# A change to a kernel

A Trainium2 kernel in Tile. Each change is traced through the code before it is run; then its result is given, and at the end why.

## The inputs

From the reference program:

~~~python
D_MODEL = 1024
BATCH = 1
SEQ = 512
DEPTH = 1
GRID_W = 64
PLE_DIM = 256
ATT_HEADS = 8
ATT_KV_HEADS = 2
HEAD_DIM = 128
Q_BLOCK = 128
ROPE_THETA = 10000.0
DN_HEADS = 8
DN_DK = 128
DN_DV = 128
CONV_K = 5
CHUNK = 64
EPS = 1e-6
ATT_W = ATT_HEADS * HEAD_DIM
KV_W = ATT_KV_HEADS * HEAD_DIM
DN_KW = DN_HEADS * DN_DK
DN_VW = DN_HEADS * DN_DV
IN_SIZES = (ATT_W, KV_W, KV_W, ATT_W,
            DN_KW, DN_KW, DN_VW, 2 * DN_HEADS, 2 * DN_HEADS, DN_VW,
            D_MODEL, D_MODEL)
IN_W = ATT_W + 2 * KV_W + ATT_W + 2 * DN_KW + DN_VW + 4 * DN_HEADS + DN_VW + 2 * D_MODEL
CTX_LEN = 256
GLA_HEADS = 4
GLA_DK = 64
GLA_DV = 128
GLA_WIDTH = GLA_HEADS * GLA_DV
GATE_RANK = 16
GATE_NORMALIZER = 16.0
POOL_WINDOWS = (2, 4, 8, 16)
POOL_GROUP = 128
POOL_WIDTH = POOL_GROUP * len(POOL_WINDOWS)
MIX_WIDTH = GLA_WIDTH + POOL_WIDTH
Q_COLS = GLA_HEADS * GLA_DK
K_COLS = GLA_HEADS * GLA_DK
V_COLS = GLA_WIDTH
G_COLS = GLA_WIDTH
A_COLS = 2 * GATE_RANK
OFF_K = Q_COLS
def setup_inputs(seed=0):
    out = dict(first_inputs(seed))
    for name, value in second_inputs(seed + 1).items():
        if name != "x":
            out[name + "_2"] = value
    return out
def setup_inputs(seed=0):
    import zlib
    import numpy as np
    out = dict(_drawn_inputs(seed))
    spreads = {}
    factors = {'q_norm': 7.639,
     'k_norm': 8.0,
     'ple_norm': 3.0,
     'norm1_g_2': 3.633,
     'b_decay_2': 3.991,
     'gla_norm_g_2': 23.201,
     'pool_scale_2': 15.747,
     'dn_norm': 5.037,
     'norm_post': 3.817,
     'norm2_g_2': 8.0}
    for name, (base, spread) in spreads.items():
        noise = np.random.default_rng([zlib.crc32(name.encode()), seed]).standard_normal(out[name].shape)
        drawn = base * np.exp(spread * noise) if base else spread * noise
        out[name] = __import__('jax').numpy.asarray(drawn.astype(out[name].dtype))
    for name, factor in factors.items():
        out[name] = (out[name] * factor).astype(out[name].dtype)
    return out
~~~

## The kernel

This version passes the check below. Parts that the changes do not touch are left out, as marked.

~~~python
import math
from contextlib import ExitStack
import numpy as np
import concourse.bass as bass
import concourse.tile as tile
from concourse import mybir
F32 = mybir.dt.float32
F32R = mybir.dt.float32r
I32 = mybir.dt.int32
AF = mybir.ActivationFunctionType
OP = mybir.AluOpType
AX = mybir.AxisListType
PSUM = bass.MemoryType.PSUM
DRAM = bass.MemoryType.DRAM
S, D, P = 512, 1024, 128
NT, NK = S // P, D // P
EPS = 1e-6
BIG = 1.0e30
def _consts():
    t = np.arange(P)
    f = np.float32
    blocks = {}
# ... lines 23 to 31 left out
    same = (t[:, None] // 64) == (t[None, :] // 64)
# ... lines 33 to 57 left out
        at = 0
# ... lines 59 to 64 left out
CONSTS, COFF = _consts()
class Kernel:
    def __init__(self, tc, A, dbg=None):
        self.tc, self.nc, self.A, self.dbg = tc, tc.nc, A, dbg
        self.uid = 0
    def nm(self, s):
        self.uid += 1
        return f"{s}_{self.uid}"
    def sb(self, pool, shape, tag, dt=F32, bufs=None):
        kw = {} if bufs is None else {"bufs": bufs}
        return pool.tile(shape, dt, tag=tag, name=self.nm(tag), **kw)
    def bank(self, tag="mm"):
        if tag == "mm":
            self.nm_ += 1
            tag = self.mmtags[self.nm_ % len(self.mmtags)]
        return (self.ps if tag in ("mm", "mx", "tp") else self.ps2).tile([P, 512], F32, tag=tag, name=self.nm("ps" + tag), bufs=self.psb[tag])
    def split(self, src, pool, shape, tag, lo_eng=None, scale=None, hi_eng=None, bufs=None):
        nc = self.nc
        hi = self.sb(pool, shape, tag + "h", F32R, bufs)
        lo = self.sb(pool, shape, tag + "l", F32R, bufs)
        nc.scalar.activation(hi, src, AF.Copy)
        self.last_lo = (lo_eng or nc.vector).tensor_tensor(lo, src, hi.bitcast(F32), op=OP.subtract)
        return hi, lo
    def load_w(self, view, c0, n, kt=NK, lo="v"):
        nc = self.nc
        hi = self.wp.tile([P, NK, 256], F32R, tag="wh", name=self.nm("wh"), bufs=self.whb)
        lo_t = self.wp.tile([P, NK, 256], F32R, tag="wl", name=self.nm("wl"), bufs=self.whb)
        for k in range(0, kt, 4):
            ks = slice(k, min(k + 4, kt))
            raw = self.wp.tile([P, 4, 256], F32, tag="wr", name=self.nm("wr"), bufs=self.wrb)
            r = raw[:, :ks.stop - k, :n]
            self.last_w = nc.sync.dma_start(r, view[:, ks, c0:c0 + n])
            nc.scalar.activation(hi[:, ks, :n], r, AF.Copy)
            eng = nc.gpsimd if lo == "m" and (k or self.lo_pool) else nc.vector
            eng.tensor_tensor(lo_t[:, ks, :n], r, hi[:, ks, :n].bitcast(F32), op=OP.subtract)
        if self.side:
            with self.tc.issue_after(self.last_w.ins):
                for _ in range(self.rate):
                    next(self.side, None)
        return hi, lo_t
    def mm3(self, out, terms):
        nc = self.nc
        n = 3 * len(terms)
        i = 0
        for ah, al, bh, bl in terms:
            for x, y in ((ah, bh), (ah, bl), (al, bh)):
                nc.tensor.matmul(out, x, y, start=i == 0, stop=i == n - 1)
                i += 1
    def proj_T(self, w, j, xs, m=128, kt=NK):
        ps = self.bank()
        c = slice(j * P, j * P + m)
        self.mm3(ps[:m, :], [(w[0][:, k, c], w[1][:, k, c], xs[k][0], xs[k][1]) for k in range(kt)])
        return ps
    def proj_tok(self, out, w, xs, t, n=256, kt=NK, ks=None):
        c = slice(t * P, (t + 1) * P)
        self.mm3(out, [(xs[k][0][:, c], xs[k][1][:, c], w[0][:, k, :n], w[1][:, k, :n]) for k in ks or range(kt)])
    def cst(self, name):
        part, o, n = COFF[name]
        return self.ct[part][:, o:o + n]
    def vcol(self, name, k=0, n=1):
        return self.vc[:, self.vcols[name] + k:self.vcols[name] + k + n]
    def bcast_row(self, pool, ap, n, tag):
        t = self.sb(pool, [P, n], tag)
        self.nc.sync.dma_start(t, bass.AP(tensor=ap.tensor, offset=ap.offset, ap=[[0, P], [1, n]]))
        return t
    def tok_stats(self, out, src, scale=1.0):
        junk = self.sb(self.jp, [P, 1024], "junk", mybir.dt.bfloat16)
        w = src.shape[-1]
        self.nc.scalar.activation(junk[:, :w], src, AF.Square, accum_out=out, scale=scale)
    def rpow(self, out, src, mul, p):
        nc = self.nc
        n = src.shape[-1]
        tmp = self.sb(self.jp, [P, 64], "rp", bufs=2)
        nc.vector.tensor_scalar(tmp[:, :n], src, mul, EPS, op0=OP.mult, op1=OP.add)
        self.last_pow = nc.gpsimd.tensor_tensor(out, tmp[:, :n], (self.chalf if p > 0 else self.cmhalf)[:, :n], op=OP.pow)
    def load_cst(self, part):
        n = CONSTS[part].shape[1]
        t = self.sb(self.cp, [P, n] if part == "cst" else [P, CONSTS["cst2"].shape[1]], "cst" if part == "cst" else "csth")
        self.nc.sync.dma_start(t[:, :n], self.A[part])
        self.ct[part] = t
    def setup(self, cp):
        nc, A = self.nc, self.A
        self.xs = []
        def load_x(t):
            xt = self.sb(self.xp, [P, D], "x0", bufs=4)
            nc.sync.dma_start(xt, A["x"][0, t * P:(t + 1) * P, :])
            self.xs.append(xt)
        load_x(0)
        load_x(1)
        self.chalf = cp.tile([P, 64], F32, name="chalf")
        self.cmhalf = cp.tile([P, 64], F32, name="cmhalf")
        nc.gpsimd.memset(self.chalf, 0.5)
        nc.gpsimd.memset(self.cmhalf, -0.5)
        rows = self.sb(self.wp, [P, S], "gth", bufs=2)[:, :P]
        self.vcols = {}
        n = 0
        for name, cnt in (("norm_pre", 8), ("dn_norm", 1), ("norm1_g_2", 8), ("norm2_g_2", 8), ("gla_norm_g_2", 1), ("pool_scale_2", 4)):
            src = A[name]
            (nc.scalar if n < 24 else nc.sync).dma_start(rows[n:n + cnt], src[0].rearrange("(r c) -> r c", c=P))
            self.vcols[name] = n
            n += cnt
        load_x(2)
        load_x(3)
        self.ct = {}
        for part in ("cst", "cst1"):
            self.load_cst(part)
        ps = self.bank("tp")
        nc.tensor.transpose(ps[:, :n], rows[:n, :], self.cst("ident")[:n, :n])
        self.vc = cp.tile([P, P], F32, name="vcols")
        nc.vector.tensor_copy(self.vc[:, :n], ps[:, :n])
        self.dnw = cp.tile([P, 1], F32, name="dnw")
        nc.vector.tensor_scalar(self.dnw, self.vcol("dn_norm"), 0.5, None, op0=OP.mult)
        rows2 = self.sb(self.wp, [P, S], "gth", bufs=2)[:, :P]
        nc.sync.dma_start(rows2[:120], A["conv_w"][0].rearrange("j (r c) -> (j r) c", c=P))
        ps = self.bank("tp")
        nc.tensor.transpose(ps[:, :120], rows2[:120, :], self.cst("ident")[:120, :120])
        self.cw = cp.tile([P, 5, 24], F32, name="cw")
        nc.vector.tensor_scalar(self.cw, ps[:, :120].rearrange("p (j r) -> p j r", j=5), 0.5, None, op0=OP.mult)
    def phase0(self):
        nc, A = self.nc, self.A
        xs = self.xs
        ss = self.sb(self.cp, [P, NT], "ss0")
        r = self.sb(self.cp, [P, NT], "r0")
        for t in range(NT):
            c = slice(t, t + 1)
# ... lines 190 to 193 left out
        for k in range(NK):
            ps = self.bank("tp")
            for t in range(NT):
                nc.tensor.transpose(ps[:, t * P:(t + 1) * P], xs[t][:, k * P:(k + 1) * P], self.cst("ident"))
            w = self.vcol("norm_pre", k)
            hi = self.sb(self.hp, [P, S], f"hTh{k}", F32R)
            lo = self.sb(self.hp, [P, S], f"hTl{k}", F32R)
            nc.scalar.activation(hi, ps, AF.Copy, scale=w)
            nc.vector.scalar_tensor_tensor(lo, ps, w, hi.bitcast(F32), op0=OP.mult, op1=OP.subtract)
            self.hT.append((hi, lo))
    def dn_gates(self):
        nc, A = self.nc, self.A
        cp = self.dc
        w = self.load_w(self.w_in, 5632, 32)
        ps = self.proj_T(w, 0, self.hT, m=32)
        bdT = self.sb(self.wp, [32, S], "gth", bufs=2)
        nc.scalar.activation(bdT, ps[:32], AF.Copy)
        ps = self.bank("tp")
        for t in range(NT):
            nc.tensor.transpose(ps[:, t * 32:t * 32 + 32], bdT[:, t * P:(t + 1) * P], self.cst("ident")[:32, :32])
        bd = self.sb(cp, [P, NT, 2, 16], "bd")
        nc.vector.tensor_copy(bd, ps[:, :128].rearrange("p (t a b) -> p t a b", t=NT, a=2))
        self.beta = self.sb(cp, [P, NT, 16], "beta")
        nc.scalar.activation(self.beta, bd[:, :, 0], AF.Tanh, scale=0.5)
        nc.vector.tensor_scalar(self.beta, self.beta, 0.5, 0.5, op0=OP.mult, op1=OP.add)
        al = self.bcast_row(cp, A["a_log"], 16, "al")
        dtb = self.bcast_row(cp, A["dt_bias"], 16, "dtb")
        ce = self.sb(cp, [P, 64], "ce")
        nc.gpsimd.memset(ce, math.e)
        ea = self.sb(cp, [P, 16], "ea")
        with self.tc.issue_after(self.last_pow.ins):
            nc.gpsimd.tensor_tensor(ea, ce[:, :16], al, op=OP.pow)
        z = self.sb(cp, [P, NT, 16], "z")
# ... lines 227 to 254 left out
        self.grow = self.dp.tile([64, P], F32, name="grow")
        nc.sync.dma_start(self.grow, gT)
    def softplus_tail(self, z, ce):
        nc = self.nc
# ... lines 259 to 286 left out
        th = self.sb(self.qp, [P, S], "cv_t", bufs=2)
        nc.scalar.activation(th, y, AF.Tanh)
        v = lambda x: x.rearrange("p (t e) -> p t e", t=NT)
        nc.vector.scalar_tensor_tensor(out, v(th), 1.0, v(y), op0=OP.add, op1=OP.mult)
    def turn4(self, src):
        ps = self.bank("tp")
        for t in range(NT):
            self.nc.tensor.transpose(ps[:, t * P:(t + 1) * P], src[:, t], self.cst("ident"))
        return ps
    def dn_pair(self, g):
        hd = [self.sb(self.qp, [P, NT, 6, P], "hd", bufs=3) for _ in range(2)]
        vT = [self.sb(self.qp, [P, NT, P], "vT", bufs=2) for _ in range(2)]
        for c0, ch, dst in ((3584, 8, [x[:, :, 0] for x in hd]), (2560, 0, [x[:, :, 1] for x in hd]), (4608, 16, vT)):
            w = self.load_w(self.w_in, c0 + g * 256, 256, lo="m")
            for j in range(2):
                self.conv_silu(self.proj_T(w, j, self.hT), ch + g * 2 + j, dst[j])
        for j in range(2):
            self.dn_head(g * 2 + j, hd[j], vT[j])
# ... lines 305 to 322 left out
        be = self.beta.rearrange("p t (d h) -> p t d h", d=2)[:, :, :, h]
        nc.vector.tensor_tensor(sc, be, rc[:, :, None].to_broadcast([P, NT, 2]), op=OP.mult)
        nc.vector.tensor_scalar(ns, sc, -1.0, None, op0=OP.mult)
        rows = self.sb(self.qp, [P, NT, 2, P], "rows", bufs=1)
        g0 = self.grow
        nc.sync.dma_start(rows, bass.AP(tensor=g0.tensor, offset=g0.offset + h * P, ap=[[0, P], [16 * P, NT], [8 * P, 2], [1, P]]))
# ... lines 329 to 354 left out
    def dn_solve(self, vp):
        nc = self.nc
        M = vp.tile([P, 64, 64], F32, name="slvM")
# ... lines 358 to 376 left out
    def xblk(self, x, d, b):
        return x.rearrange("g (i j) -> i g j", i=64)[:, d * 64 + b * 32:d * 64 + b * 32 + 32]
# ... lines 379 to 431 left out
    def scan_load(self, vp, g):
        nc = self.nc
        G = 2
        hd = {}
        early = self.scn0 if g % 2 == 0 else None
        def tiles(ts):
            for t in ts:
                hd[t] = self.sb(early or vp, [P, G, 6, P], "hdl", bufs=2 if early else 6)
                for i in range(G):
                    nc.sync.dma_start(hd[t][:, i], self.spill[g * G + i][:, t])
        tiles((0, 3))
        T = []
# ... lines 444 to 459 left out
    def sbank(self):
        self.nb += 1
        return self.bank(("dn", "mx", "dn", "ad")[self.nb % 4])
    def scan_step(self, vp, g, step, d):
        nc = self.nc
        G = 2
        hd, T, o, St, wrote = self.scn[g]
        r4 = lambda x: x[:, :G * P].rearrange("p (h e) -> p h e", h=G)
        H = slice(g * G, g * G + G)
# ... lines 469 to 476 left out
        if first:
            R = vt
        else:
# ... lines 480 to 482 left out
            R = self.sb(vp, [P, G, P], "R", bufs=4)
# ... lines 484 to 526 left out
    def scan_norm(self, vp, g):
        nc = self.nc
        G = 2
        o = self.scn.pop(g)[2]
        H = slice(g * G, g * G + G)
# ... lines 532 to 555 left out
        rows = {}
# ... lines 557 to 615 left out
    def att_q(self, g):
        nc = self.nc
        ss = self.sb(self.tp, [P, NT, 2], "ssaq", bufs=2)
        r = self.sb(self.tp, [P, NT, 2], "raq", bufs=2)
        w = self.load_w(self.w_in, g * 256, 256, lo="m")
        q = self.rope_pair(w, "q_norm", ss, lambda: [self.sb(self.ap, [P, 2, 2, P], tag, bufs=n) for tag, n in (("ra", 4), ("rb", 2))])
        fl = lambda x: x.rearrange("p a b -> p (a b)")
        nc.vector.tensor_scalar(r, ss, 1.0, EPS * P, op0=OP.mult, op1=OP.add)
        self.last_pow = nc.gpsimd.tensor_tensor(fl(r), fl(r), self.cmhalf[:, :8], op=OP.pow)
        return q, r
    def att_z(self, g):
        w = self.load_w(self.w_in, 1536 + g * 256, 256, lo="m")
        return [self.gate_silu(self.proj_T(w, j, self.hT), self.sb(self.ap, [P, S], "az", bufs=4)) for j in range(2)]
    def att_core(self, g, qr, us):
        chains = [self.att_head(g * 2 + j, j, qr, us[j]) for j in range(2)]
        while chains:
            chains = [c for c in chains if next(c, 1) is None]
    def att_head(self, h, j, qr, u):
        nc = self.nc
# ... lines 635 to 642 left out
        for t in range(NT):
# ... lines 644 to 647 left out
            red = nc.vector.tensor_reduce(mx[:, 0:1], sc, axis=AX.X, op=OP.max)
            if h == 1 and t == 1:
                self.first_q = red
            nc.vector.tensor_scalar(mx[:, 1:2], mx[:, 0:1], r[:, t, j:j + 1], -1.0, op0=OP.mult, op1=OP.mult)
# ... lines 652 to 663 left out
                nc.tensor.transpose(ps[:, t * P:(t + 1) * P], pts[t][:, kc * P:(kc + 1) * P], self.cst("ident"))
            ph, pl = self.split(ps, self.ap, [P, S], "pT", bufs=2)
            vc = slice((kc % 2) * 256 + (h // 4) * P, (kc % 2) * 256 + (h // 4) * P + P)
            vh, vl = self.vs[kc // 2]
            for a, b in ((vh, ph), (vh, pl), (vl, ph)):
                nc.tensor.matmul(o, a[:, vc], b, start=i == 0, stop=i == n - 1)
                i += 1
            yield
        nc.vector.scalar_tensor_tensor(u, o, 0.5, u, op0=OP.mult, op1=OP.mult)
        nc.sync.dma_start(self.ya_d[h], u)
    def gate_silu(self, ps, u=None):
        nc = self.nc
        th = self.sb(self.wp, [P, S], "gth", bufs=2)
        u = self.sb(self.wp, [P, S], "ty", bufs=2) if u is None else u
        nc.scalar.activation(th, ps, AF.Tanh, scale=0.5)
        nc.vector.scalar_tensor_tensor(u, th, 1.0, ps, op0=OP.add, op1=OP.mult)
        return u
    def gate_unit(self, c0, dst, g, silu):
        nc = self.nc
        w = self.load_w(self.w_in, c0 + g * 256, 256, lo="m")
        for j in range(2):
            ps = self.proj_T(w, j, self.hT)
            if silu:
                o = self.gate_silu(ps)
            else:
                o = self.sb(self.wp, [P, S], "gth", bufs=2)
                nc.scalar.activation(o, ps, AF.Tanh, scale=0.5)
            nc.sync.dma_start(dst[g * 2 + j], o)
    def mix_half(self, pool, gate_d, wname, xs, add_d=None, out_d=None):
        nc, A = self.nc, self.A
        out = []
        wv = A[wname][0].rearrange("(k p) c -> p k c", p=P)
        for g in range(4):
            wb = self.load_w(wv, g * 256, 256, lo="m")
            for j in range(2):
                c = g * 2 + j
                th = self.sb(pool, [P, S], "mth", bufs=2)
                nc.sync.dma_start(th, gate_d[c])
                y = self.proj_T(wb, j, xs)
                m = self.sb(self.wp, [P, S], "ty", bufs=2)
                nc.vector.scalar_tensor_tensor(m, th, 1.0, y, op0=OP.add, op1=OP.mult)
                if out_d is not None:
                    nc.sync.dma_start(out_d[c], m)
                else:
                    ad = self.sb(pool, [P, S], "mad", bufs=2)
                    nc.sync.dma_start(ad, add_d[c])
                    nc.gpsimd.tensor_tensor(m, m, ad, op=OP.add)
                    out.append(self.split(m, pool, [P, S], f"mx{c}"))
        return out
    def gemm_tok(self, view, xs, dst, evac, ncol=1024, kt=NK, c0=0):
        for g in range(ncol // 256):
            w = self.load_w(view, c0 + g * 256, 256, kt=kt)
            for tp in range(NT // 2):
                ps = self.bank()
                for i in range(2):
                    self.proj_tok(ps[:, i * 256:(i + 1) * 256], w, xs, tp * 2 + i, kt=kt)
                evac(ps.rearrange("p (t c) -> p t c", t=2), tp, slice(g * 256, g * 256 + 256))
    def resid(self, x, y, wb, out, scale):
        nc = self.nc
        ss = self.sb(self.cp, [P, NT], "rss", bufs=2)
        r = self.sb(self.cp, [P, NT], "rr", bufs=2)
        for t in range(NT):
            c = slice(t, t + 1)
            self.tok_stats(ss[:, c], y[:, t], scale=scale)
            self.rpow(r[:, c], ss[:, c], 1.0 / D, -0.5)
            if scale != 1.0:
                nc.vector.tensor_scalar(r[:, c], r[:, c], scale, None, op0=OP.mult)
            nc.vector.scalar_tensor_tensor(y[:, t], y[:, t], r[:, c], wb, op0=OP.mult, op1=OP.mult)
            nc.vector.tensor_tensor(out[:, t], x[:, t], y[:, t], op=OP.add)
    def turn_split(self, x, pool, tag):
        nc = self.nc
        out = []
        for k in range(NK):
            ps = self.bank("tp")
            for t in range(NT):
                nc.tensor.transpose(ps[:, t * P:(t + 1) * P], x[:, t, k * P:(k + 1) * P], self.cst("ident"))
            out.append(self.split(ps, pool, [P, S], f"{tag}{k}"))
        return out
    def ada(self, pl):
# ... lines 743 to 747 left out
        nc.tensor.transpose(ps[:, :16], cr, self.cst("ident")[:16, :16])
        th = self.sb(pl, [P, 16], "cth")
        sc = self.sb(pl, [P, NK, 2], "csil")
        nc.scalar.activation(th, ps[:, :16], AF.Tanh, scale=0.5)
        nc.vector.scalar_tensor_tensor(th, th, 1.0, ps[:, :16], op0=OP.add, op1=OP.mult)
        nc.vector.tensor_scalar(sc.rearrange("p k a -> p a k"), th.rearrange("p (a k) -> p a k", a=2), 0.5, None, op0=OP.mult)
        w = A["w_ada_2"][0].rearrange("(k p) c -> k p c", p=P)
        mod_d = self.dp.tile([2, 48 * P], F32, name="mod_d")
# ... lines 756 to 771 left out
        rows = self.sb(pl, [64, P], "mrows")
# ... lines 773 to 785 left out
        self.mod_d = mod_d
    def mod_row(self, pool, v, tag):
        return self.bcast_row(pool, self.mod_d[0, v * D:(v + 1) * D], D, tag)
    def norm_mod_T(self, x, nt, which, pool, tag, npool=None):
# ... lines 790 to 805 left out
            y = self.sb(self.wp, [P, S], "ty", bufs=2)
# ... lines 807 to 809 left out
    def gla_decay(self, aT, t, out):
        nc = self.nc
        ps = self.bank("dn")
        nc.tensor.matmul(ps, aT[:, t * P:(t + 1) * P], self.wdec, start=True, stop=True)
        e = self.sb(self.gp, [P, S], "lse", bufs=2)
        nc.scalar.activation(e, ps, AF.Abs)
        nc.scalar.activation(e, e, AF.Exp, scale=-1.0)
        nc.scalar.activation(e, e, AF.Ln, bias=1.0)
        nc.vector.scalar_tensor_tensor(out, ps, 0.0, e, op0=OP.min, op1=OP.subtract)
    def a_low(self, xs, n):
        nc = self.nc
        w = self.load_w(self.w2, 1536, 32)
        ps = self.bank()
        self.mm3(ps[:32, :n], [(w[0][:, k, :32], w[1][:, k, :32], xs[k][0], xs[k][1]) for k in range(NK)])
        aT = self.sb(self.gp, [64, S], "aT", bufs=1)
        nc.gpsimd.memset(aT, 0.0)
        nc.gpsimd.memset(aT[32:33], 1.0)
        nc.scalar.activation(aT[:32, :n], ps[:32, :n], AF.Copy)
        return aT
# ... lines 829 to 874 left out
    def gla_proj(self, hT, g1):
        nc = self.nc
        aT = self.a_low(hT, S)
        self.ls = self.sb(g1, [P, NT, S], "ls")
        for t in range(NT):
            self.gla_decay(aT, t, self.ls[:, t])
        self.gkT, self.gqT = [], []
        for c0, dst, sc, tag in ((256, self.gkT, 1.0, "gk"), (0, self.gqT, 0.125, "gq")):
            w = self.load_w(self.w2, c0, 256, lo="m")
            for j in range(2):
                o = self.sb(g1, [P, S], f"{tag}{j}")
                nc.scalar.activation(o, self.proj_T(w, j, hT), AF.Copy, scale=sc)
                dst.append(o)
        self.gv = self.sb(g1, [P, NT, S], "gv")
        def ev(ps, tp, c):
            nc.scalar.activation(self.gv[:, tp * 2:tp * 2 + 2, c], ps, AF.Copy)
        self.gemm_tok(self.w2, hT, None, ev, ncol=512, c0=512)
        self.gu = []
        for g in range(2):
            w = self.load_w(self.w2, 1024 + g * 256, 256, lo="m")
            for j in range(2):
                o = self.sb(g1, [P, S], f"gu{g}{j}")
                self.gate_silu(self.proj_T(w, j, hT), o)
                self.gu.append(o)
    def gla(self):
# ... lines 900 to 990 left out
        for h in range(4):
            ps = self.turn4(og[:, :, h])
            y = self.sb(self.wp, [P, S], "ty", bufs=2)
            nc.vector.scalar_tensor_tensor(y, ps, gw, self.gu[h], op0=OP.mult, op1=OP.mult)
            out.append(self.split(y, self.up2, [P, S], f"go{h}"))
        return out
    def pool_mix(self, hT):
# ... lines 998 to 1004 left out
        for g2 in range(2):
            w = self.load_w(self.w2, 1568 + g2 * 256, 256, lo="m")
            for j in range(2):
# ... lines 1008 to 1045 left out
                mh, ml = self.split(mf, pp, [P, S], "pmx", bufs=1)
                wr = self.sb(pp, [P, P], "pw", bufs=1)
                nc.sync.dma_start(wr, A["w_pool_2"][0, gi])
                wh, wl = self.split(wr, pp, [P, P], "pws", bufs=2)
                po = self.bank("tp")
                self.mm3(po, [(wh, wl, mh, ml)])
                y = self.sb(self.wp, [P, S], "ty", bufs=2)
                nc.scalar.activation(y, po, AF.Copy, scale=self.vcol("pool_scale_2", gi))
                out.append(self.split(y, self.up, [P, S], f"po{gi}"))
        return out
    def moe_rows(self, hp):
        nc, A = self.nc, self.A
        self.gta = self.mod_row(hp, 2, "gta")
        self.wr = self.sb(hp, [P, NK, 36], "wrt")
        nc.sync.dma_start(self.wr[:, :, :4], A["w_router_group_2"][0].rearrange("(k p) c -> p k c", p=P))
        nc.sync.dma_start(self.wr[:, :, 4:], A["w_router_expert_2"][0].rearrange("(k p) c -> p k c", p=P))
        ps = self.bank("dn")
        for k in range(NK):
            nc.tensor.matmul(ps[:1, :36], self.m2[:, 1, k:k + 1], self.wr[:, k], start=k == 0, stop=k == NK - 1)
        self.wsc = self.wr
        nc.vector.tensor_tensor(self.wsc, self.wr, self.m2[:, 0][:, :, None].to_broadcast([P, NK, 36]), op=OP.mult)
        row = self.sb(hp, [1, 36], "wshr")
        nc.vector.tensor_copy(row, ps[:1, :36])
        ps = self.bank("dn")
        nc.tensor.matmul(ps[:, :36], self.cst("ones")[:1, :], row, start=True, stop=True)
        self.wsh = self.sb(hp, [P, 36], "wsh")
        nc.vector.tensor_copy(self.wsh, ps[:, :36])
        self.x3_d = self.dp.tile([S, D], F32, name="x3_d")
        self.mss = self.sb(self.mp, [P, NT], "mss")
        self.mss4 = self.sb(self.mp, [P, NT, 4], "mss4")
        self.mr = self.sb(self.mp, [P, NT], "mr")
        self.lg = self.sb(self.mp, [P, NT, 36], "lg")
        self.gi = self.sb(self.mp, [P, NT, 32, 5], "gi", F32R)
        nc.vector.tensor_copy(self.gi[:, :, :, 0], self.cst("tok")[:, :, None].to_broadcast([P, NT, 32]))
    def moe_logits(self, x, hp, ts, g, lg):
        nc = self.nc
        n = len(ts)
        pv = self.bank("tp")[:, :n * 256].rearrange("p (t k c) -> p t k c", t=n, k=2)
        for i, t in enumerate(ts):
            for k in range(2):
                nc.tensor.transpose(pv[:, i, k], x[:, t, (g * 2 + k) * P:(g * 2 + k + 1) * P], self.cst("ident"))
        hT = self.sb(hp, [P, 2, 2, P], "h2T", bufs=2)
        nc.scalar.activation(hT[:, :n], pv, AF.Copy)
        for i, t in enumerate(ts):
            for k in range(2):
                f = g * 2 + k
                nc.tensor.matmul(lg[:, t % 2 * 36:t % 2 * 36 + 36], hT[:, i, k], self.wsc[:, f], start=False, stop=f == NK - 1 and t % 2 == 1)
    def moe_norm(self, lg, tp):
        nc = self.nc
        c = slice(tp * 2, tp * 2 + 2)
        nc.vector.tensor_reduce(self.mss[:, c], self.mss4[:, c], axis=AX.X, op=OP.add)
        self.rpow(self.mr[:, c], self.mss[:, c], 1.0 / D, -0.5)
        for i in range(2):
            t = tp * 2 + i
            nc.vector.scalar_tensor_tensor(self.lg[:, t], lg[:, i * 36:(i + 1) * 36], self.mr[:, t:t + 1], self.wsh, op0=OP.mult, op1=OP.add)
        r, rh = self.mr[:, c][:, :, None].to_broadcast([P, 2, 32]), self.gi[:, c, :, 3]
        nc.gpsimd.tensor_copy(rh, r)
        nc.gpsimd.tensor_tensor(self.gi[:, c, :, 4], r, rh.bitcast(F32), op=OP.subtract)
    def first_hot(self, v, mx, n):
        nc, mp = self.nc, self.mp
        eq = self.sb(mp, [P, NT, n], f"fh{n}")
        i = self.cst("iota8")[:, None, :n].to_broadcast([P, NT, n])
        nc.vector.tensor_tensor(eq, v, mx[:, :, None].to_broadcast([P, NT, n]), op=OP.is_equal)
        nc.vector.tensor_tensor(eq, eq, i, op=OP.mult)
        m = self.sb(mp, [P, NT], "fhm")
        nc.vector.tensor_reduce(m, eq, axis=AX.X, op=OP.min)
        oh = self.sb(mp, [P, NT, n], self.nm("oh"))
        nc.vector.tensor_tensor(oh, i, m[:, :, None].to_broadcast([P, NT, n]), op=OP.is_equal)
        return oh
    def moe_route(self):
        nc, mp = self.nc, self.mp
        V = nc.vector
        T3 = lambda n, tag: self.sb(mp, [P, NT, n], tag)
        T2 = lambda tag: self.sb(mp, [P, NT], tag)
        b3 = lambda x, n: x[:, :, None].to_broadcast([P, NT, n])
        v4 = lambda x: x.rearrange("p t (g e) -> p t g e", g=4)
        e4 = lambda x: x[:, :, None, :].to_broadcast([P, NT, 4, 8])
        lg, le = self.lg[:, :, :4], self.lg[:, :, 4:].rearrange("p t (g e) -> p t g e", g=4)
        gm, gp = T2("gm"), T2("gpr")
        V.tensor_reduce(gm, lg, axis=AX.X, op=OP.max)
        ge = T3(4, "ge")
        V.tensor_tensor(ge, lg, b3(gm, 4), op=OP.subtract)
        nc.scalar.activation(ge, ge, AF.Exp)
        ohg = self.first_hot(lg, gm, 4)
        sel = self.sb(mp, [P, NT, 4, 8], "sel")
        g4 = ohg[:, :, :, None].to_broadcast([P, NT, 4, 8])
        V.tensor_tensor(sel, le, g4, op=OP.mult)
        ls = T3(8, "lsel")
        V.tensor_reduce(ls, sel.rearrange("p t g e -> p t e g"), axis=AX.X, op=OP.add)
        m1, m2 = T2("m1x"), T2("m2x")
        V.tensor_reduce(m1, ls, axis=AX.X, op=OP.max)
        oh1 = self.first_hot(ls, m1, 8)
        ls2 = T3(8, "ls2")
        V.scalar_tensor_tensor(ls2, oh1, -3.0e38, ls, op0=OP.mult, op1=OP.add)
        V.tensor_reduce(m2, ls2, axis=AX.X, op=OP.max)
        w1, w2 = T2("w1"), T2("w2")
        V.tensor_tensor(w2, m2, m1, op=OP.subtract)
        nc.scalar.activation(w2, w2, AF.Exp)
        oh2 = self.first_hot(ls2, m2, 8)
        ohs = T3(8, "ohs")
        V.tensor_tensor(ohs, oh1, oh2, op=OP.add)
        mask = T3(32, "mask")
        V.tensor_tensor(v4(mask), g4, e4(ohs), op=OP.mult)
        mf = mask.rearrange("p t e -> p (t e)")
        ps = self.bank("dn")
        nc.tensor.matmul(ps[:, :128], self.cst("s_b"), mf, start=True, stop=False)
        for u in range(1, NT):
            nc.tensor.matmul(ps[:, u * 32:128], self.cst("ones"), mf[:, :128 - u * 32], start=False, stop=u == NT - 1)
        V.tensor_reduce(gp, ge, axis=AX.X, op=OP.add)
        V.reciprocal(gp, gp)
        V.tensor_scalar(w1, w2, 1.0, None, op0=OP.add)
        V.reciprocal(w1, w1)
        V.tensor_tensor(w1, w1, gp, op=OP.mult)
        V.tensor_tensor(w2, w2, w1, op=OP.mult)
        V.tensor_tensor(oh1, oh1, b3(w1, 8), op=OP.mult)
        V.tensor_tensor(oh2, oh2, b3(w2, 8), op=OP.mult)
        V.tensor_tensor(oh1, oh1, oh2, op=OP.add)
        gate = T3(32, "gate")
        V.tensor_tensor(v4(gate), g4, e4(oh1), op=OP.mult)
        V.tensor_copy(self.gi[:, :, :, 1], gate)
        V.tensor_tensor(self.gi[:, :, :, 2], gate, self.gi[:, :, :, 1].bitcast(F32), op=OP.subtract)
        self.rk1 = T3(32, "rk1")
        V.scalar_tensor_tensor(self.rk1, ps[:, :128].rearrange("p (t e) -> p t e", t=NT), 1.0, mask, op0=OP.add, op1=OP.mult)
        self.mask = mask
    def moe_rounds(self):
        nc, mp = self.nc, self.mp
# ... lines 1172 to 1182 left out
    def moe_slots(self, ps, rk, gi, iota):
        nc = self.nc
        hot = self.sb(self.mq, [P, NT, 2, 64], "hot", F32R, bufs=2)
        for i in range(2):
            nc.vector.tensor_tensor(hot[:, :, i], iota[:, None, :].to_broadcast([P, NT, 64]), rk[:, :, i:i + 1].to_broadcast([P, NT, 64]), op=OP.is_equal)
        for t in range(NT):
            nc.tensor.matmul(ps, hot[:, t].rearrange("p i s -> p (i s)"), gi[:, t].rearrange("p e c -> p (e c)"), start=t == 0, stop=t == NT - 1)
    def moe_slot_tiles(self):
        return [self.sb(self.mp, [P, 16], "sl" + a, I32 if a == "i" else F32) for a in "figr"]
# ... lines 1192 to 1204 left out
    def moe_pair(self, wi, wo, tf, ti, g, rt):
        nc, mq = self.nc, self.mq
        X = self.sb(mq, [P, D], "X", bufs=self.xb)
        self.gather = nc.gpsimd.indirect_dma_start(out=X, out_offset=None, in_=self.x3_d, in_offset=bass.IndirectOffsetOnAxis(ap=ti, axis=0))
        nc.vector.tensor_scalar(X, X, rt, None, op0=OP.mult)
        XT = self.sb(mq, [P, NK, P], "XT", bufs=2)
# ... lines 1211 to 1221 left out
        th = self.sb(mq, [P, 256], "mth", bufs=2)
# ... lines 1223 to 1226 left out
        for k in range(2):
            nc.tensor.transpose(pt[:, k * P:(k + 1) * P], th[:, k * P:(k + 1) * P], self.cst("ident"))
        hT = self.sb(mq, [P, 2, P], "mhT", bufs=1)
        nc.vector.tensor_copy(hT, pt[:, :256].rearrange("p (k c) -> p k c", k=2))
        yh = self.sb(mq, [P, D], "yh", F32R, bufs=self.yb)
        yl = self.sb(mq, [P, D], "yl", F32R, bufs=self.yb)
        for n in range(2):
# ... lines 1234 to 1239 left out
            y = self.sb(mq, [P, 512], "my", bufs=2)
            nc.vector.scalar_tensor_tensor(y, po, g, self.gtm[:, cs], op0=OP.mult, op1=OP.mult)
            nc.scalar.activation(yh[:, cs], y, AF.Copy)
            nc.vector.tensor_tensor(yl[:, cs], y, yh[:, cs].bitcast(F32), op=OP.subtract)
# ... lines 1244 to 1259 left out
    def we_loads(self):
# ... lines 1261 to 1263 left out
        for pr in range(16):
            for q in range(3):
                for i in range(2):
                    pool, bufs = self.wepools[self.wpat[n % len(self.wpat)]]
                    n += 1
                    w = self.sb(pool, [P, 4, 512] if q < 2 else [P, 2, D], "we", bufs=bufs)
                    src = wi_d[pr * 2 + i].rearrange("(k p) c -> p k c", p=P)[:, q * 4:q * 4 + 4] if q < 2 else wo_d[pr * 2 + i].rearrange("(k p) c -> p k c", p=P)
                    self.last_we = nc.sync.dma_start(w, src)
                    yield pr, q, i, w
    def we_next(self):
        with self.tc.issue_after(self.last_w.ins):
            pr, q, i, w = next(self.wegen)
        self.we[pr, q, i] = w
        return pr, q
    def moe(self, x):
        tc, nc, A, mp = self.tc, self.nc, self.A, self.mp
        sl = self.moe_slot_tiles()
        def slots(lo, hi):
            ps = self.bank("dn")
            for pr in range(lo, hi):
                e = slice(pr * 2, pr * 2 + 2)
                self.moe_slots(ps[:, (pr - lo) * 10:(pr - lo) * 10 + 10], self.rk1[:, :, e], self.gi[:, :, e], self.cst("iota64"))
            return self.moe_slot_cols(ps[:, :(hi - lo) * 10].rearrange("p (n c) -> p n c", c=10), sl, lo, hi)
        cols = slots(0, 1)
        ys = []
        for pr in range(16):
            while (pr, 2, 1) not in self.we:
                at = self.we_next()
                if at == (2, 0):
                    tc.add_manual_dep(self.last_we.ins, self.gather.ins.name, mybir.DependencyInfo(mybir.DependencyClass.Sync, mybir.DependencyReason.DATA), reason="after the gather")
                    self.last_w = self.last_we
            we = lambda q, i: self.we[pr, q, i]
            wi = [lambda k, i=i: we(k // 4, i)[:, k % 4] for i in range(2)]
            wo = [lambda k, i=i: we(2, i)[:, k] for i in range(2)]
            ys.append(self.moe_pair(wi, wo, *cols[pr]))
            if pr == 0:
                cols += slots(1, 2)
            if pr < 3:
                with tc.issue_after(self.marks[0].ins), tc.issue_after(self.marks[1].ins):
                    cols += slots(2 << pr, 4 << pr)
                    if pr == 2:
                        self.moe_rounds()
            if len(ys) == 2 or pr >= 14:
                self.moe_add(x, ys)
                ys = []
    def moe_more(self, x, wpool):
        tc, nc, A, mp, mq = self.tc, self.nc, self.A, self.mp, self.mq
        from concourse.bass import ds
        wi_d, wo_d = A["w_expert_in_2"][0], A["w_expert_out_2"][0]
        io = self.sb(mp, [P, 64], "iotar")
        nc.vector.tensor_copy(io, self.cst("iota64"))
        nmore = nc.values_load(self.nmore[0:1, 0:1], min_val=0, max_val=7)
        with tc.If(nmore > 0):
            with tc.For_i(0, nmore, 1):
                nc.vector.tensor_scalar(io, io, 64.0, None, op0=OP.add)
                with tc.For_i(0, 32, 2) as e0:
# ... lines 1320 to 1324 left out
                    for i in range(2):
                        a = [self.sb(wpool, [P, 4, 512], "we", bufs=self.web) for _ in range(2)]
                        b = self.sb(wpool, [P, 2, D], "we", bufs=self.web)
                        v = wi_d[ds(e0 + i, 1)].rearrange("o (k p) c -> p (o k) c", p=P)
                        for q in range(2):
# ... lines 1330 to 1338 left out
    def final(self, x, fp):
# ... lines 1340 to 1342 left out
        nc.sync.dma_start(fg, bass.AP(tensor=row.tensor, offset=row.offset, ap=[[0, P], [1, D]]))
        ss = self.sb(self.mp, [P, NT, 2], "fss")
        r = self.sb(self.mp, [P, NT], "fr")
        for t in range(NT):
            c = slice(t, t + 1)
# ... lines 1348 to 1356 left out
    def build(self, stop=None):
        tc, nc, A = self.tc, self.nc, self.A
        pool = lambda name, side=None, **kw: tc.tile_pool(name=name, bufs=1, reuse_waits="tile", **({"side": side} if side else {}), **kw)
        stk = lambda *a, **kw: (lambda e: (e, e.enter_context(pool(*a, **kw))))(ExitStack())
        wo = lambda n: A[n][0].rearrange("(k p) c -> p k c", p=P)
        with ExitStack() as es:
            self.dp = es.enter_context(tc.tile_pool(name="dp", bufs=1, space=DRAM))
# ... lines 1364 to 1369 left out
            dt = lambda shape, name: self.dp.tile(shape, F32, name=name)
# ... lines 1371 to 1384 left out
            self.ssk = self.dc.tile([P, NT, 8], F32, name="ssk")
            self.ssq = self.dc.tile([P, NT, 8], F32, name="ssq")
            self.sc = self.dc.tile([P, NT, 16], F32, name="sc")
# ... lines 1388 to 1404 left out
                    def fill(n):
                        for f, g in units[:n]:
                            c0, dst = {"ga": (6688, self.ga_d), "gd": (7712, self.gd_d), "dz": (5664, self.dz_d)}[f]
                            self.gate_unit(c0, dst, g, f == "dz")
                        del units[:n]
# ... lines 1410 to 1436 left out
            with pool("scn0", side="right") as self.scn0, pool("scn", side="right") as vp:
# ... lines 1438 to 1440 left out
                for n in range(10):
# ... lines 1442 to 1445 left out
                    while chains:
                        chains = [c for c in chains if next(c, 1) is None]
                    for g in range(4):
                        if n == 2 * g + 3 and g < 3:
                            self.scan_norm(vp, g)
                n0 = tc.cur_priority
# ... lines 1452 to 1458 left out
                for h in range(8):
                    y = self.sb(self.wp, [P, S], "ty", bufs=2)
                    nc.sync.dma_start(y, self.ya_d[h])
                    ag.append(self.split(y, rp1, [P, S], f"ag{h}"))
# ... lines 1463 to 1469 left out
            es_x, xp = stk("xr", side="right")
            es_m, mp = stk("mxp", side="right")
            es_g, rp2 = stk("rp2")
            dng = []
            for h in range(6):
                y = self.sb(self.wp, [P, S], "ty", bufs=2)
                nc.sync.dma_start(y, self.yd_d[h])
                dng.append(self.split(y, rp2, [P, S], f"dg{h}"))
            mixT = self.mix_half(mp, self.gd_d, "w_br_dn", dng + self.dlast, add_d=self.ma_d)
            es_g.close()
            es_d.close()
# ... lines 1481 to 1483 left out
            with pool("ep") as ep:
# ... lines 1485 to 1493 left out
                    def ev(ps, tp, c):
                        nc.scalar.activation(y[:, tp * 2:tp * 2 + 2, c], ps, AF.Copy)
                    self.gemm_tok(wo("w_out"), mixT, None, ev)
                    es_m.close()
                    def ev(ps, tp, c):
                        nc.scalar.activation(e[:, tp * 2:tp * 2 + 2, c], ps, AF.Copy)
                    self.gemm_tok(wo("w_ple_proj"), pT, None, ev, kt=2)
                    self.resid(x, y, wb, x, 0.5)
                es_t, x1p = stk("x1p", side="right")
                x1T = self.turn_split(x, x1p, "x1T")
                wb = self.bcast_row(ep, A["ple_norm"], D, "plen")
                def ev(ps, tp, c):
                    th = self.sb(self.wp, [P, S], "gth", bufs=2)
                    v = lambda a: a.rearrange("p (t c) -> p t c", t=2)
                    nc.scalar.activation(v(th), ps, AF.Tanh, scale=0.5)
                    ec = e[:, tp * 2:tp * 2 + 2, c]
                    nc.vector.scalar_tensor_tensor(ec, v(th), 1.0, ec, op0=OP.add, op1=OP.mult)
                self.gemm_tok(wo("w_ple_gate"), x1T, None, ev)
                self.load_cst("cst2")
                with pool("cxp", side="right") as cxp:
                    self.gp = cxp
                    self.ctx_states(cxp)
                es_t.close()
                self.resid(x, e, wb, x, 0.5)
            nc.sync.dma_start(self.x2_d, x)
# ... lines 1519 to 1521 left out
            es_u, self.up = stk("up")
            es_u2, self.up2 = stk("up2")
            es_g1, g1 = stk("g1")
            es_h, h1p = stk("h1")
            with pool("nn", side="right") as nnp:
                h1T = self.norm_mod_T(x, NT, 0, h1p, "h1", nnp)
            es_x.close()
            with pool("ga") as self.gp, pool("pp", side="right") as self.pp:
                po = self.pool_mix(h1T)
                self.gla_proj(h1T, g1)
            es_h.close()
            es_p, self.mp = stk("mp", side="right")
            NW = (3, 6, 5)
            es_wa0, wa0 = stk("weA0", side="right")
            self.wpat = [i for i, n in enumerate(NW) for _ in range(n)]
            self.wepools = [(wa0, NW[0])]
            self.wegen, self.we = self.we_loads(), {}
            for _ in range(NW[0]):
                self.we_next()
            self.itok = self.sb(self.mp, [P, S], "itok")
            nc.sync.dma_start(self.itok, A["itok"])
            self.gtm = self.mod_row(self.mp, 5, "gtm")
            with pool("gp") as self.gp:
                go = self.gla()
            es_g1.close()
            self.go = go + po
            es_x, xp = stk("xr2", side="right")
            if stop == "gla":
                return self.fin(self.dbg, es_u2, es_u, es_x, es_w, es_p2)
            es_wa, wa = stk("weA", side="right")
            self.wepools.append((wa, NW[1]))
            x = self.sb(xp, [P, NT, D], "x")
            with pool("h2p", side="right") as hp:
                self.moe_rows(hp)
                for g in range(4):
                    c = slice(g * 256, g * 256 + 256)
# ... lines 1558 to 1561 left out
                for g in range(4):
                    w = self.load_w(wo("w_out_2"), g * 256, 256, lo="m")
                    for _ in range(2):
                        if len(self.we) < NW[0] + NW[1]:
                            self.we_next()
                    c = slice(g * 256, g * 256 + 256)
                    for tp in range(2):
                        ps = self.bank()
                        for i in range(2):
                            self.proj_tok(ps[:, i * 256:(i + 1) * 256], w, self.go, tp * 2 + i, ks=(4, 5, 6, 7, 0, 1, 2, 3))
                        y = self.sb(self.wp, [P, S], "ty", bufs=2)
                        v, ps = (a.rearrange("p (t c) -> p t c", t=2) for a in (y, ps))
                        for i in (slice(0, 1), slice(1, 2)) if (g, tp) == (3, 1) else (slice(0, 2),):
                            n = i.stop - i.start
                            ts = slice(tp * 2 + i.start, tp * 2 + i.stop)
                            nc.vector.tensor_tensor(v[:, i], ps[:, i], self.gta[:, None, c].to_broadcast([P, n, 256]), op=OP.mult)
                            nc.vector.tensor_tensor(x[:, ts, c], x[:, ts, c], v[:, i], op=OP.add)
                            self.moe_logits(x, hp, range(ts.start, ts.stop), g, lg[tp])
                            for t in range(ts.start, ts.stop):
                                self.tok_stats(self.mss4[:, t, g:g + 1], x[:, t, c])
                        nc.sync.dma_start(self.x3_d[tp * 256:tp * 256 + 256, c].rearrange("(t p) c -> p t c", p=P), x[:, tp * 2:tp * 2 + 2, c])
                        if g == 3:
                            self.moe_norm(lg[tp], tp)
                self.moe_route()
            es_u2.close()
            es_u.close()
            es_u0.close()
            es_w.close()
            self.x = x
            if stop == "h2":
                return self.fin(self.dbg, es_wa, es_p, es_x, es_p2)
            self.xb, self.yb = 2, 3
            with pool("weB") as wb, pool("mq") as self.mq:
                self.wepools.append((wb, NW[2]))
                self.moe(x)
                self.web = NW[1]
                self.final(x, self.mq)
                self.moe_more(x, wa)
            for e_ in (es_wa, es_x, es_wa0, es_p, es_p2):
                e_.close()
    def fin(self, dbg, *stacks):
        dbg(self)
        for e in stacks:
            e.close()
_INS = [
# ... lines 1607 to 1611 left out
def kernel(**inputs):
# ... lines 1613 to 1616 left out
    for name, a in [(n, inputs[n]) for n in _INS] + list(CONSTS.items()):
        a = np.ascontiguousarray(a)
        arrays[f"in_{name}_dram"] = a
        aps[name] = nc.dram_tensor(f"in_{name}_dram", a.shape, mybir.dt.from_np(a.dtype), kind="ExternalInput").ap()
    aps["out"] = nc.dram_tensor("out_0_dram", (1, S, D), F32, kind="ExternalOutput").ap()
# ... lines 1622 to 1626 left out
~~~

## The check

Each version is built for the chip and then run in the instruction-level simulator with its race detector on. The run must end, and the outputs must be finite and agree with the reference within bounds. A version can fail by a data race, a semaphore race, a deadlock, NaN or inf, wrong values, a read of memory that it has not written, or a refusal by the build. The simulator fills memory that was never written with NaN and refuses most reads of bytes that still belong to an earlier tile. Tile gives a tile its slot at its first write; tiles of one tag take their slots in the order in which the code first writes them, while other ready work may be reordered; a deadlock over slots is found when the kernel is built.

## Change 1, to the kernel above

~~~diff
--- before.py
+++ after.py
@@ -155,7 +155,7 @@
         self.cmhalf = cp.tile([P, 64], F32, name="cmhalf")
         nc.gpsimd.memset(self.chalf, 0.5)
         nc.gpsimd.memset(self.cmhalf, -0.5)
-        rows = self.sb(self.wp, [P, S], "gth", bufs=2)[:, :P]
+        rows = self.sb(self.wp, [P, S], "ty", bufs=2)[:, :P]
         self.vcols = {}
         n = 0
         for name, cnt in (("norm_pre", 8), ("dn_norm", 1), ("norm1_g_2", 8), ("norm2_g_2", 8), ("gla_norm_g_2", 1), ("pool_scale_2", 4)):
@@ -174,7 +174,7 @@
         nc.vector.tensor_copy(self.vc[:, :n], ps[:, :n])
         self.dnw = cp.tile([P, 1], F32, name="dnw")
         nc.vector.tensor_scalar(self.dnw, self.vcol("dn_norm"), 0.5, None, op0=OP.mult)
-        rows2 = self.sb(self.wp, [P, S], "gth", bufs=2)[:, :P]
+        rows2 = self.sb(self.wp, [P, S], "ty", bufs=2)[:, :P]
         nc.sync.dma_start(rows2[:120], A["conv_w"][0].rearrange("j (r c) -> (j r) c", c=P))
         ps = self.bank("tp")
         nc.tensor.transpose(ps[:, :120], rows2[:120, :], self.cst("ident")[:120, :120])
@@ -206,7 +206,7 @@
         cp = self.dc
         w = self.load_w(self.w_in, 5632, 32)
         ps = self.proj_T(w, 0, self.hT, m=32)
-        bdT = self.sb(self.wp, [32, S], "gth", bufs=2)
+        bdT = self.sb(self.wp, [32, S], "ty", bufs=2)
         nc.scalar.activation(bdT, ps[:32], AF.Copy)
         ps = self.bank("tp")
         for t in range(NT):
@@ -673,8 +673,8 @@
         nc.sync.dma_start(self.ya_d[h], u)
     def gate_silu(self, ps, u=None):
         nc = self.nc
-        th = self.sb(self.wp, [P, S], "gth", bufs=2)
-        u = self.sb(self.wp, [P, S], "ty", bufs=2) if u is None else u
+        th = self.sb(self.wp, [P, S], "ty", bufs=2)
+        u = th if u is None else u
         nc.scalar.activation(th, ps, AF.Tanh, scale=0.5)
         nc.vector.scalar_tensor_tensor(u, th, 1.0, ps, op0=OP.add, op1=OP.mult)
         return u
@@ -686,7 +686,7 @@
             if silu:
                 o = self.gate_silu(ps)
             else:
-                o = self.sb(self.wp, [P, S], "gth", bufs=2)
+                o = self.sb(self.wp, [P, S], "ty", bufs=2)
                 nc.scalar.activation(o, ps, AF.Tanh, scale=0.5)
             nc.sync.dma_start(dst[g * 2 + j], o)
     def mix_half(self, pool, gate_d, wname, xs, add_d=None, out_d=None):
@@ -1055,7 +1055,6 @@
         return out
     def moe_rows(self, hp):
         nc, A = self.nc, self.A
-        self.gta = self.mod_row(hp, 2, "gta")
         self.wr = self.sb(hp, [P, NK, 36], "wrt")
         nc.sync.dma_start(self.wr[:, :, :4], A["w_router_group_2"][0].rearrange("(k p) c -> p k c", p=P))
         nc.sync.dma_start(self.wr[:, :, 4:], A["w_router_expert_2"][0].rearrange("(k p) c -> p k c", p=P))
@@ -1289,7 +1288,7 @@
         for pr in range(16):
             while (pr, 2, 1) not in self.we:
                 at = self.we_next()
-                if at == (2, 0):
+                if at == (2, 0) and self.we.get((2, 0, 1)):
                     tc.add_manual_dep(self.last_we.ins, self.gather.ins.name, mybir.DependencyInfo(mybir.DependencyClass.Sync, mybir.DependencyReason.DATA), reason="after the gather")
                     self.last_w = self.last_we
             we = lambda q, i: self.we[pr, q, i]
@@ -1503,7 +1502,7 @@
                 x1T = self.turn_split(x, x1p, "x1T")
                 wb = self.bcast_row(ep, A["ple_norm"], D, "plen")
                 def ev(ps, tp, c):
-                    th = self.sb(self.wp, [P, S], "gth", bufs=2)
+                    th = self.sb(self.wp, [P, S], "ty", bufs=2)
                     v = lambda a: a.rearrange("p (t c) -> p t c", t=2)
                     nc.scalar.activation(v(th), ps, AF.Tanh, scale=0.5)
                     ec = e[:, tp * 2:tp * 2 + 2, c]
@@ -1531,7 +1530,7 @@
                 self.gla_proj(h1T, g1)
             es_h.close()
             es_p, self.mp = stk("mp", side="right")
-            NW = (3, 6, 5)
+            NW = (3, 7, 4)
             es_wa0, wa0 = stk("weA0", side="right")
             self.wpat = [i for i, n in enumerate(NW) for _ in range(n)]
             self.wepools = [(wa0, NW[0])]
@@ -1540,7 +1539,7 @@
                 self.we_next()
             self.itok = self.sb(self.mp, [P, S], "itok")
             nc.sync.dma_start(self.itok, A["itok"])
-            self.gtm = self.mod_row(self.mp, 5, "gtm")
+            self.gta = self.mod_row(self.mp, 2, "gate")
             with pool("gp") as self.gp:
                 go = self.gla()
             es_g1.close()
@@ -1582,6 +1581,7 @@
                         nc.sync.dma_start(self.x3_d[tp * 256:tp * 256 + 256, c].rearrange("(t p) c -> p t c", p=P), x[:, tp * 2:tp * 2 + 2, c])
                         if g == 3:
                             self.moe_norm(lg[tp], tp)
+                self.gtm = self.mod_row(self.mp, 5, "gate")
                 self.moe_route()
             es_u2.close()
             es_u.close()
~~~

### Trace

1. The diff, hunk by hunk:
   - `setup`: `rows` and `rows2` move from tag "gth" to tag "ty" in `self.wp`, `[P, S]` F32, 2 slots of 2 KiB.
   - `dn_gates`: `bdT` `[32, S]` moves from "gth" to "ty".
   - `gate_silu`: `th` moves to "ty"; with no `u` given, `u` is `th` itself.
   - `gate_unit`: the non-silu `o` moves to "ty".
   - `moe_rows`: the load of `self.gta` into `hp` is removed.
   - `moe`: the dependency on the gather also requires `self.we.get((2, 0, 1))`.
   - `ev` of the PLE gate: `th` moves to "ty".
   - `NW` goes from (3, 6, 5) to (3, 7, 4).
   - Before `gla`, `self.gtm` in tag "gtm" is replaced by `self.gta = self.mod_row(self.mp, 2, "gate")`.
   - After the `w_out_2` loop, `self.gtm = self.mod_row(self.mp, 5, "gate")` is added, right before `self.moe_route()`.

2. `rows`, `rows2`, `bdT`. Could three tiles on two slots block one another? `rows` is filled by six DMAs to 8+1+8+8+1+4 = 30 partitions, read by one transpose of `rows[:n]`, then dead. `rows2` takes the second slot, 120 partitions written and 120 read. `bdT` needs the first slot again, and its last reader, the transpose, depends only on `rows` and `ident`. No reader of an older tile waits for a newer one. All bytes read are written first: `bdT` is written by `nc.scalar.activation(bdT, ps[:32], AF.Copy)` over all S columns. Closed.

3. `gate_silu` in place. Does `scalar_tensor_tensor(u, th, 1.0, ps, ...)` with `u` = `th` spoil its input? Output and first input are the same addresses, element for element, with no offset; the second input is PSUM, so there is one PSUM operand, which the Trainium skill's PSUM page allows for VectorE. The overlap hazard that the skill's VectorE page describes comes from partial overlap at a shift; here the shift is zero. Value: (tanh + 1)·ps as before. In `gate_unit` the DMA out then reads `o`. For `att_z` and `gla_proj`, `u` is a separate tile and `th` is released after the vector op. Nothing wrong follows.

4. The remaining "ty" users: `mix_half` takes `m`, the `ag` and `dng` loops take `y`, `gla` and `pool_mix` take `y`, and the `w_out_2` loop takes `y`. Does any printed one hold two "ty" tiles while asking for a third? In each printed body one "ty" tile is written, consumed by a split, an add or a DMA, and never needed after the next allocation. The PLE `ev` holds one `th` per call. The unprinted parts of `norm_mod_T` show one `y`. Nothing printed blocks.

5. `NW = (3, 7, 4)`. `wpat` has 14 entries: 0 three times, 1 seven times, 2 four times. Three loads go out before `gla`. In the `w_out_2` loop there are at most 8 calls, capped at 10 entries, so 7 run: n = 3 to 9, all pool 1. `wepools[2]` is first indexed at n = 10, which is after `self.wepools.append((wb, NW[2]))`. So the index is in range.
   Space: one tile is 4·512·4 = 8192 bytes. `wa` grows by 8192, `wb` shrinks by 8192. During `h2p`, `hp` loses `gta` (4096) and `wp` loses the two "gth" slots (4096), if no left-out line uses "gth". That offsets `wa`.

6. The changed condition in `moe`. At `pr` = 0, entries up to (1, 1, 1) are present, 10 in all, so the while loop is skipped and `moe_pair` sets `self.gather`. At `pr` = 1 the two (1, 2) tiles come. At `pr` = 2, (2, 0, 0) returns (2, 0) but `self.we.get((2, 0, 1))` is None, so no dependency is added. Then (2, 0, 1) is stored by `we_next` before the test, so the branch is taken once, provided that the tile object is truthy. The dependency only delays a weight load; the weight tile's own slot wait is separate. No correctness loss for (2, 0, 0).

7. `gta` moved into `mp`. Is it written before its read? `mod_row` issues a DMA from `self.mod_d`, set at the end of `ada`; the reader is `self.gta[:, None, c]` in the `w_out_2` loop, after it in the code. Row 2 is the row read before. The name is the same. Closed.

8. `gtm` in tag "gate". `mp` comes from `stk("mp", side="right")`, whose `pool` passes `bufs=1`, and `bcast_row` gives no `bufs`, so tag "gate" has one slot. The first tile is `gta`; `gtm`'s DMA must wait for `gta`'s last read, the multiply at g = 3, tp = 1, i = 1. That read needs matmul results in the bank and a slot of tag "ty", and nothing from `moe_route`. So `gtm` gets the slot. Does another tile carry the same tag?

9. `moe_route` sets `nc, mp = self.nc, self.mp` and `T3 = lambda n, tag: self.sb(mp, [P, NT, n], tag)`, then `gate = T3(32, "gate")`. That is the tag string "gate" in the very same pool. `sb` passes `tag=tag` unchanged; only `name` gets a unique suffix. So tag "gate" now has three tiles in code order on one slot:
   - `gta`, first written before `gla`;
   - `gtm`, first written by the DMA just before `moe_route`;
   - `gate`, first written by `V.tensor_tensor(v4(gate), g4, e4(oh1), op=OP.mult)`.
   Before the change "gate" held only the third; `gtm` had its own tag.

10. When is `gtm`'s slot freed? Its reader is in `moe_pair`: `nc.vector.scalar_tensor_tensor(y, po, g, self.gtm[:, cs], op0=OP.mult, op1=OP.mult)`, called 16 times from `self.moe(x)`. The release depends on all accessors, so it comes after the last of them.
    Could those reads run before `gate` is written? Operand `g`, with `ti` and `rt`, comes from `cols[pr]`, from `moe_slot_cols(ps...)`. That `ps` is filled by `moe_slots` from `self.gi[:, :, e]`, columns 0 to 4. Columns 1 and 2 are written by `V.tensor_copy(self.gi[:, :, :, 1], gate)` and the subtract after it, both reading `gate`. So the first read of `gtm` needs `gate`.

11. The cycle: `gate`'s first write waits for `gtm`'s release; the release waits for `moe_pair`; `moe_pair` waits for the slot matmuls; these wait for `gi`; `gi` waits for `gate`. Could reordering let `gate` go first? Tiles of one tag are first written in code order, and `gtm`'s DMA precedes `moe_route`. Giving `gate` the slot first is therefore excluded, and there is no second slot.

12. Weighing. Steps 2 to 7 leave no printed fault; the space figures roughly cancel. The tag collision in steps 9 to 11 holds on every schedule and rests on printed lines only. A deadlock over slots is found when the kernel is built, before any data flows. The forecast is a deadlock on the single "gate" slot of `mp`.

Verdict before the run: it deadlocks (chance of passing: 3 in 100).

### Result

The version deadlocked.

~~~text
DeadlockException: Deadlock detected!
Tile gate_2101_10976 (needed by I-10977, InstTensorTensor from kernel.py::1163) is waiting for a slot of tag 'gate' of pool 'mp' (bufs=1); all of that tag's slots are held by gate_2075_10915.
If the tiles on a line above must be live at the same time, raise bufs= for their tag or give some of them another tag.
  line 1622, in kernel: with tile.TileContext(nc, schedule_with_timeline_sim=True) as tc:
~~~

## Trying a fix

Steps 9 to 11 found this fault. `gate_2101_10976` is the tile of `T3(32, "gate")`, wanted by I-10977 at line 1163; the holder `gate_2075_10915` is `gtm`, in the one slot (bufs=1) of tag 'gate' in pool 'mp'. The modulation rows need a tag apart from the routing tile.

~~~diff
--- before.py
+++ after.py
@@ -1540,5 +1540,5 @@
             self.itok = self.sb(self.mp, [P, S], "itok")
             nc.sync.dma_start(self.itok, A["itok"])
-            self.gta = self.mod_row(self.mp, 2, "gate")
+            self.gta = self.mod_row(self.mp, 2, "gtm")
             with pool("gp") as self.gp:
                 go = self.gla()
@@ -1582,5 +1582,5 @@
                         if g == 3:
                             self.moe_norm(lg[tp], tp)
-                self.gtm = self.mod_row(self.mp, 5, "gate")
+                self.gtm = self.mod_row(self.mp, 5, "gtm")
                 self.moe_route()
             es_u2.close()
~~~

`gtm` then waits only for the last read of `gta`, which needs nothing from routing, and `gate` has its own slot. `mp` grows by 512 bytes over the failing version, back to its size before the change. The 8192 bytes added to `wa` are offset by 4096 from `hp` and 4096 from "gth", unless a left-out line still uses "gth". That space total is the main risk; a pass is likely. Chance of passing: 83 in 100.

The patched version passed the check.

The run confirms that the rows fit in a slot apart from `gate`; it was not made on a chip. The patch cures the fault and keeps the rows' sharing, at 512 bytes more in `mp` than the failing version. Retagging `T3(32, "gate")` would also do. The forecast's "waits only for the last read of `gta`" is too narrow: the load also reads `self.mod_d`. No other hunk was tested alone.

## Why change 1 failed

The deciding rules come from the code and the tag rule stated with the check: `pool` passes `bufs=1`, equal tag strings in one pool share its slot, and first writes keep code order. Before the change `gtm` had its own tag "gtm" and `gta` lived in `hp`, so `gate` waited for neither. The build stops while the instructions are being ordered, so no program exists and nothing reaches a chip.

The trace in hindsight. The forecast before the run was right, by the real cause. Steps 9 to 11 decided it.

Step 12 says that the collision "rests on printed lines only". That holds for the shared tag, but step 10's link from `cols[pr]` to the slot matmuls passes through `moe_slot_cols`, whose body is left out; the message's holder and waiter fit that link. Step 5's space sum and steps 2 and 4 on "ty" also rested partly on left-out lines; the patched version keeps all those edits, which settles them for the check. Step 4 is wrong to say that the unprinted parts of `norm_mod_T` show one `y`: the line that takes `y` is printed, and the lines left out show nothing.

Step 6's doubt about the truth of a tile is settled only so far: the patched version keeps the condition and passes, so evaluating it does no harm. Whether the dependency was added at (2, 0, 1) the result does not show.

To carry over. When a change retags a tile, search every tile of that pool for the same tag string, those taken through short helpers such as `T3` included, and count them against the tag's `bufs`. Where a tile must wait for a slot, check whether any access to the tile that holds it depends on the tile that waits.
